# Tail of the last phase: the token-major mean of squares and its root on one two-column PSUM tile, the regrouped final transposes, and the output stores

A Trainium2 kernel in Tile, reviewed for correctness before it was run.

## The reference

~~~python
import math
import jax, jax.numpy as jnp
from jax import lax
import numpy as np
D_MODEL = 2048
BATCH = 1
SEQ = 1024
DEPTH = 1
D_MIX = D_MODEL
SB_HEADS = 8
SB_HEAD_DIM = 128
SB_WIDTH = SB_HEADS * SB_HEAD_DIM
DF_HEADS = 8
DF_QK_DIM = 64
DF_V_DIM = 2 * DF_QK_DIM
DF_WIDTH = DF_HEADS * DF_V_DIM
ROPE_DIM = DF_QK_DIM // 4
ROPE_THETA = 500000.0
PLE_DIM = 256
Q_BLOCK = 128
NORM_EPS = 1e-6
SUBLN_EPS = 1e-5
LAMBDA_STD = 0.1
IN_SIZES = (SB_WIDTH, SB_WIDTH, SB_WIDTH, SB_WIDTH,
            DF_HEADS * 2 * DF_QK_DIM, DF_HEADS * 2 * DF_QK_DIM,
            DF_WIDTH, DF_WIDTH)
IN_COLS = sum(IN_SIZES)
kernel_name = "hybrid_stickbreak_diffattn_ple"
def rmsnorm(x, g, eps=NORM_EPS):
    xf = x.astype(jnp.float32)
    y = xf * lax.rsqrt(jnp.mean(xf * xf, axis=-1, keepdims=True) + eps)
    return (y * g.astype(jnp.float32)).astype(x.dtype)
def partial_rope(x, pos):
    half = ROPE_DIM // 2
    inv_freq = ROPE_THETA ** (-jnp.arange(0, ROPE_DIM, 2, dtype=jnp.float32) / ROPE_DIM)
    ang = pos.astype(jnp.float32)[:, None] * inv_freq[None, :]
    cos = jnp.cos(ang)[:, None, None, :].astype(x.dtype)
    sin = jnp.sin(ang)[:, None, None, :].astype(x.dtype)
    x1 = x[..., :half]
    x2 = x[..., half:ROPE_DIM]
    rot = jnp.concatenate([x1 * cos - x2 * sin, x2 * cos + x1 * sin], axis=-1)
    return jnp.concatenate([rot, x[..., ROPE_DIM:]], axis=-1)
def stick_breaking_attention(q, k, v):
    B, S, H, Dh = q.shape
    nb = S // Q_BLOCK
    scale = Dh ** -0.5
    kpos = jnp.arange(S)
    qb = q.reshape(B, nb, Q_BLOCK, H, Dh).transpose(1, 0, 2, 3, 4)
    def block(args):
        qi, bi = args
        z = jnp.einsum('bqhd,bkhd->bhqk', qi, k).astype(jnp.float32) * scale
        qpos = bi * Q_BLOCK + jnp.arange(Q_BLOCK)
        mask = kpos[None, :] < qpos[:, None]
        log_not_beta = jnp.where(mask, -jax.nn.softplus(z), 0.0)
        later = lax.cumsum(log_not_beta, axis=3, reverse=True) - log_not_beta
        w = jnp.where(mask, jnp.exp(jax.nn.log_sigmoid(z) + later), 0.0)
        return jnp.einsum('bhqk,bkhd->bqhd', w.astype(v.dtype), v)
    out = lax.map(block, (qb, jnp.arange(nb)))
    return out.transpose(1, 0, 2, 3, 4).reshape(B, S, H, Dh)
def differential_attention(q, k, v, lam):
    B, S, H, _, dq = q.shape
    nb = S // Q_BLOCK
    scale = dq ** -0.5
    kpos = jnp.arange(S)
    qb = q.reshape(B, nb, Q_BLOCK, H, 2, dq).transpose(1, 0, 2, 3, 4, 5)
    def block(args):
        qi, bi = args
        s = jnp.einsum('bqhcd,bkhcd->bhcqk', qi, k).astype(jnp.float32) * scale
        qpos = bi * Q_BLOCK + jnp.arange(Q_BLOCK)
        mask = kpos[None, :] <= qpos[:, None]
        pr = jax.nn.softmax(jnp.where(mask, s, -jnp.inf), axis=-1)
        a = pr[:, :, 0] - lam * pr[:, :, 1]
        return jnp.einsum('bhqk,bkhd->bqhd', a.astype(v.dtype), v)
    out = lax.map(block, (qb, jnp.arange(nb)))
    return out.transpose(1, 0, 2, 3, 4).reshape(B, S, H, v.shape[-1])
def setup_inputs(seed: int = 0) -> dict:
    key = jax.random.key(seed)
    ks = jax.random.split(key, 16)
    f32 = jnp.float32
    nrm = lambda k, shape, scale: jax.random.normal(k, shape, f32) * scale
    return {
        "x": nrm(ks[0], (BATCH, SEQ, D_MODEL), 1.0),
        "p": nrm(ks[1], (DEPTH, BATCH, SEQ, PLE_DIM), 1.0),
        "norm_mix_g": 1.0 + nrm(ks[2], (DEPTH, D_MODEL), 0.02),
        "w_in": nrm(ks[3], (DEPTH, D_MODEL, IN_COLS), D_MODEL ** -0.5),
        "lambda_q1": nrm(ks[4], (DEPTH, DF_QK_DIM), LAMBDA_STD),
        "lambda_k1": nrm(ks[5], (DEPTH, DF_QK_DIM), LAMBDA_STD),
        "lambda_q2": nrm(ks[6], (DEPTH, DF_QK_DIM), LAMBDA_STD),
        "lambda_k2": nrm(ks[7], (DEPTH, DF_QK_DIM), LAMBDA_STD),
        "subln_g": 1.0 + nrm(ks[8], (DEPTH, DF_V_DIM), 0.02),
        "w_out": nrm(ks[9], (DEPTH, D_MIX, D_MODEL), D_MIX ** -0.5),
        "norm_ple_g": 1.0 + nrm(ks[10], (DEPTH, D_MODEL), 0.02),
        "w_ple_gate": nrm(ks[11], (DEPTH, D_MODEL, D_MODEL), D_MODEL ** -0.5),
        "w_ple_proj": nrm(ks[12], (DEPTH, PLE_DIM, D_MODEL), PLE_DIM ** -0.5),
        "norm_final_g": 1.0 + nrm(ks[13], (D_MODEL,), 0.02),
    }
def reference(x, p, norm_mix_g, w_in, lambda_q1, lambda_k1, lambda_q2, lambda_k2, subln_g,
              w_out, norm_ple_g, w_ple_gate, w_ple_proj, norm_final_g):
    B, S, _ = x.shape
    pos = jnp.arange(S)
    split_at = [int(v) for v in np.cumsum(IN_SIZES)[:-1]]
    h = x
    for i in range(DEPTH):
        lambda_init = 0.8 - 0.6 * math.exp(-0.3 * i)
        hn = rmsnorm(h, norm_mix_g[i])
        proj = hn @ w_in[i]
        sb_q, sb_k, sb_v, sb_g, df_q, df_k, df_v, df_g = jnp.split(proj, split_at, axis=-1)
        sb_shape = (B, S, SB_HEADS, SB_HEAD_DIM)
        sb_out = stick_breaking_attention(sb_q.reshape(sb_shape), sb_k.reshape(sb_shape),
                                          sb_v.reshape(sb_shape)).reshape(B, S, SB_WIDTH)
        qk_shape = (B, S, DF_HEADS, 2, DF_QK_DIM)
        dq = partial_rope(df_q.reshape(qk_shape), pos)
        dk = partial_rope(df_k.reshape(qk_shape), pos)
        lam = (jnp.exp(jnp.sum(lambda_q1[i] * lambda_k1[i]).astype(jnp.float32))
               - jnp.exp(jnp.sum(lambda_q2[i] * lambda_k2[i]).astype(jnp.float32))
               + lambda_init)
        df_out = differential_attention(dq, dk, df_v.reshape(B, S, DF_HEADS, DF_V_DIM), lam)
        df_out = rmsnorm(df_out, subln_g[i], SUBLN_EPS) * (1.0 - lambda_init)
        df_out = df_out.reshape(B, S, DF_WIDTH)
        mixed = jnp.concatenate([sb_out * jax.nn.silu(sb_g), df_out * jax.nn.silu(df_g)], axis=-1)
        h = h + mixed @ w_out[i]
        gate = jax.nn.sigmoid(rmsnorm(h, norm_ple_g[i]) @ w_ple_gate[i])
        h = h + gate * (p[i] @ w_ple_proj[i])
    return rmsnorm(h, norm_final_g)
_drawn_inputs = setup_inputs
def setup_inputs(seed=0):
    import zlib
    import numpy as np
    out = dict(_drawn_inputs(seed))
    spreads = {}
    factors = {'norm_mix_g': 3.93,
     'lambda_k1': 6.312,
     'lambda_q2': 6.707,
     'subln_g': 69.371,
     'norm_ple_g': 200.0,
     'norm_final_g': 21.283,
     'p': 3.172,
     'w_ple_gate': 4.517,
     'w_ple_proj': 3.175}
    for name, (base, spread) in spreads.items():
        noise = np.random.default_rng([zlib.crc32(name.encode()), seed]).standard_normal(out[name].shape)
        drawn = base * np.exp(spread * noise) if base else spread * noise
        out[name] = __import__('jax').numpy.asarray(drawn.astype(out[name].dtype))
    for name, factor in factors.items():
        out[name] = (out[name] * factor).astype(out[name].dtype)
    return out
~~~

## The kernel before

This version passed the check below.

Parts that the change does not touch are left out, as marked.

~~~python
import math
from collections import deque
from contextlib import ExitStack
from functools import partial
import numpy as np
import concourse.bass as bass
import concourse.tile as tile
from concourse import mybir
from concourse import bacc as _bacc
from concourse.bass_utils import run_bass_kernel_spmd
F32 = mybir.dt.float32
F32R = mybir.dt.float32r
BF16 = mybir.dt.bfloat16
AF = mybir.ActivationFunctionType
ALU = mybir.AluOpType
AX = mybir.AxisListType
P = 128
D = 2048
S = 1024
HALF = 512
NK = D // P
H = 8
SB_SCALE = 128.0 ** -0.5
DF_SCALE = 64.0 ** -0.5
ORDER = [hd for j in range(8) for hd in (H + j, j)]
NVG = 2 * H
EARLY = ORDER[-2:]
KT = [2 * pc + k2 + 8 * kh for pc in range(4) for k2 in range(2) for kh in range(2)]
EPS = 1e-6
SUB_EPS = 1e-5
PRIO = 300
GVT = 1, 2, 3, 4, 5, 6, 7, 8, 14, 15, 16, 17
GLAT = {'S4': 4, 'S1': 4, 'S2': 4}
TICK = {
# ... lines 35 to 55 left out
NEG = -1.0e30
# ... lines 57 to 59 left out
def _body(ctx, nc, tc, ap):
    PSUM = bass.MemoryType.PSUM
    const = ctx.enter_context(tc.tile_pool(name="const", bufs=1))
    xp = ctx.enter_context(tc.tile_pool(name="xp", bufs=1))
    wp = ctx.enter_context(tc.tile_pool(name="wp", bufs=2))
    ev = ctx.enter_context(tc.tile_pool(name="ev", bufs=1))
    pp = ctx.enter_context(tc.tile_pool(name="pp", bufs=2, space=PSUM))
    dram = ctx.enter_context(tc.tile_pool(name="dram", bufs=1, space=bass.MemoryType.DRAM))
    V, G, A, T = nc.vector, nc.gpsimd, nc.scalar, nc.tensor
    gvec = const.tile([P, 3, NK], F32, name="gvec", tag="gvec")
    A.dma_start(gvec, ap["gvec"])
    ident = const.tile([P, P], F32, name="ident", tag="ident")
    masks = const.tile([P, P], BF16, name="masks", tag="masks")
    subg = const.tile([P, 1], F32, name="subg", tag="subg")
    lamv = ev.tile([P, 4, 64], F32, name="lamv", tag="sm", bufs=5)
    onesr = const.tile([P, P], F32R, name="onesr", tag="onesr")
    ones = onesr.bitcast(F32)
    G.memset(ones, 1.0 / P)
    eps6 = const.tile([P, 1], F32, name="eps6", tag="eps6")
    G.memset(eps6, EPS)
    eps5 = const.tile([P, 1], F32, name="eps5", tag="eps5")
    G.memset(eps5, SUB_EPS)
    lsum = const.tile([P, 2], F32, name="lsum", tag="lsum")
    lam = const.tile([P, 1], F32, name="lam", tag="lam")
    LOGS, SIGS = "natural_log_exp_and_others", "sigmoid_and_others"
# ... lines 85 to 94 left out
    lastadd, lastx, lastw, lastsig = [None], [None], [None], [None]
    def rstd_from(ms, scale, eps_t, eps, out, t):
        A.activation(out, ms, AF.Ln, bias=eps_t[:, 0:1], scale=scale)
        A.activation(out, out, AF.Exp, scale=-0.5)
# ... lines 99 to 101 left out
    class SumSq:
        def __init__(self, pool, tag, bufs=1, sq=("sq", 2)):
            self.sq = sq
            self.acc = pool.tile([P, HALF], F32, name="ssq", tag=tag, bufs=bufs)
            self.first = True
            self.tail = []
        def add(self, t, eng=G):
# ... lines 109 to 111 left out
            else:
                s = ev.tile([P, HALF], F32, name="sq", tag=self.sq[0], bufs=self.sq[1])
                A.activation(s, t, AF.Square)
                lastadd[0] = eng.tensor_tensor(self.acc, self.acc, s, op=ALU.add)
        def add_last(self, ts):
            for t in ts:
                s = ev.tile([P, HALF], F32, name="sq", tag="sq", bufs=2)
                A.activation(s, t, AF.Square)
                self.tail.append(s)
        def rstd(self, pool, tag):
            ps = pp.tile([P, HALF], F32, name="ssps", tag="t")
# ... lines 123 to 126 left out
            out = pool.tile([P, HALF], F32, name="rstd", tag=tag, bufs=1)
            rstd_from(ps, 1.0 / NK, eps6, EPS, out, self.acc)
            return out
    def split_scaled(kt, src, gcol, place=None):
        place = kt if place is None else place
        h = xp.tile([P, HALF], F32R, name=f"xh{kt}", tag=f"xh{place}")
        l = xp.tile([P, HALF], F32R, name=f"xl{kt}", tag=f"xl{place}")
# ... lines 134 to 140 left out
    def wraw_of(wsrc, pc):
        raw = wp.tile([P, 2, 2, 2, P], F32, name="wraw", tag="wraw", bufs=2)
        nc.sync.dma_start(raw, wsrc[pc])
        return raw
    def wprep(wsrc, pc, half, hd, by_halves=False, raw=None):
        loaded = raw is not None
        if not loaded:
            raw = wp.tile([P, 2, 2, 2, P], F32, name="wraw", tag="wraw", bufs=2)
        hi = wp.tile([P, 2, 2, 2, P], F32R, name="whi", tag="whi")
        lo = wp.tile([P, 2, 2, 2, P], F32R, name="wlo", tag="wlo")
# ... lines 151 to 204 left out
    wlo_d = dram.tile([2 * H, 4, P, 2, 2, 2, P], F32R, name="wlo_d", tag="wlo_d")
    wout_d = dram.tile([8, 2, 2, P, HALF], F32R, name="wout_d", tag="wout_d")
    stream = Stream()
    side = Side()
    def unit(X, acc=None, mid=None):
        if acc is None:
            acc = [pp.tile([P, HALF], F32, name=f"acc{c}", tag="acc", bufs=2) for c in range(2)]
# ... lines 212 to 226 left out
    mixed_d = dram.tile([2, NK, P, HALF], F32, name="mixed_d", tag="mixed_d")
    comb_d = dram.tile([2, 4, 4, P, HALF], F32, name="comb_d", tag="comb_d")
    xcomb_d = dram.tile([4, 4, P, HALF], F32, name="xcomb_d", tag="xcomb_d")
    vgpart_d = dram.tile([NVG, P, HALF], F32, name="vgpart_d", tag="vgpart_d")
    vg_d = dram.tile([2, 2, NVG, P, HALF], F32, name="vg_d", tag="vg_d")
    h_d = dram.tile([2, NK, P, HALF], F32, name="h_d", tag="h_d")
    part_d = dram.tile([8, P, HALF], F32, name="part_d", tag="part_d")
    half_d = dram.tile([2, NK, P, HALF], F32, name="half_d", tag="half_d")
    k_d = dram.tile([2 * H, P, 2 * HALF], F32R, name="k_d", tag="k_d")
    kl_d = dram.tile([H, P, HALF], F32R, name="kl_d", tag="kl_d")
    v_d = dram.tile([2 * H, P, 2 * HALF], F32R, name="v_d", tag="v_d")
    KA = [[(H + 4 * ph + i, 4 * ph + i) for i in range(4)] for ph in range(2)]
    def mixed(half, hd, t):
# ... lines 240 to 243 left out
        if half == 1:
            n = ev.tile([P, HALF], F32, name="neg", tag="xt", bufs=4)
# ... lines 246 to 259 left out
    def attention(at, pz, half, hd, q, qz, K, KL, VV, sg, vg, rcol):
# ... lines 261 to 265 left out
        def row_block(nm, rb):
            if rb == 3:
                return at.tile([P, S], F32, name=nm, tag="qz")
            return at.tile([P, S], F32, name=nm, tag="bt", bufs=3)
# ... lines 270 to 272 left out
        def scores(c, rb):
            z = pz.tile([P, S], F32, name="z", tag="z")
# ... lines 275 to 293 left out
            def masked():
                mask = masks
                if rb == 3:
                    zm = ev.tile([P, P], F32, name="zm", tag="zm", bufs=1)
# ... lines 298 to 302 left out
        def weights(rb, c):
# ... lines 304 to 306 left out
            if sb:
                def one():
                    pt = at.tile([P, S], F32, name="pt", tag="pt")
# ... lines 310 to 324 left out
            def top():
                mx = at.tile([P, 1], F32, name="mx", tag="mx", bufs=8)
# ... lines 327 to 332 left out
            def one(mx):
                et = at.tile([P, S], F32, name="et", tag="pt") if c else row_block("et", rb)
                if c == 0:
                    es[rb, 2] = at.tile([P, 2], F32, name="l", tag="l", bufs=8)
# ... lines 337 to 353 left out
        def values():
            if sb:
                vps = pz.tile([P, 8, P], F32, name="vps", tag="z")[:, 0:4, :]
            else:
                vps = pp.tile([P, 4, P], F32, name="vps", tag="t")
            for j in range(4):
                T.transpose(vps[:, j, :], vg[0][:, j * P:(j + 1) * P], ident)
            v = at.tile([P, 2, 4, P], F32R, name="v", tag="v")
# ... lines 362 to 368 left out
        def turn(pr, g):
            g0 = 2 * (pr + g)
            tp = pp.tile([P, 2, 2 * P], F32, name="tp", tag="t")
# ... lines 372 to 376 left out
            wh = at.tile([P, 2, 2 * P], F32R, name="awh", tag="awh")
            wl = at.tile([P, 2, 2 * P], F32R, name="awl", tag="awl")
            with tc.high_priority(offset=PRIO if sb else 0):
                parts(pr, g, tp, wh, wl)
        def parts(pr, g, tp, wh, wl):
            lead = None
            o = slice(0, 2)
            if g == 0:
                lead = at.tile([P, 2, P], F32R, name="lead", tag="lead")
# ... lines 386 to 399 left out
        def mix(pr, g):
            if g == 0:
                avs[pr] = pp.tile([P, 4, P], F32, name="av", tag="t")
# ... lines 403 to 419 left out
            if sb:
                sm = ev.tile([P, 2, P], F32, name="sm", tag="sm", bufs=5)
            else:
                if pr == 0:
                    avs["both"] = ev.tile([P, 4, P], F32, name="avb", tag="ssq")
# ... lines 425 to 436 left out
            def squared():
                both = avs["both"].rearrange("p a b -> p (a b)")
                sq = ev.tile([P, HALF], F32, name="sqv", tag="xt", bufs=4)
                A.activation(sq, both, AF.Square)
                V.scalar_tensor_tensor(sg, both, subg[:, 0:1], sg, op0=ALU.mult, op1=ALU.mult)
                sqh = ev.tile([P, HALF], F32R, name="sqh", tag="xt", bufs=4)
                A.copy(sqh, sq)
                sqs[0] = both, sq, sqh
            def low():
                both, sq, sqh = sqs[0]
                sql = ev.tile([P, HALF], F32R, name="sql", tag="xt", bufs=4)
# ... lines 448 to 451 left out
        def norm():
            rs_, t, sqh, sql = sqs[0]
            msq = pp.tile([P, HALF], F32, name="msq", tag="t")
# ... lines 455 to 495 left out
    with tc.tile_pool(name="at", bufs=2) as at, tc.tile_pool(name="pz", bufs=2, space=PSUM) as pz:
        SWAP = [i + 8 if i < 8 else i - 8 if i < 16 else i for i in range(32)]
        BUFS = {"cs": 1, "bt": 3}
        man = tc.manual_schedule(engines={T.engine})
        man.__enter__()
        PLACE = {
# ... lines 502 to 509 left out
        WRING = [("wp", "whi"), ("at", "bt"), ("wp", "wlo"), ("at", "bt"), ("wp", "whi"), ("at", "bt"), ("wp", "wlo"),
                 ("at", "st"), ("at", "cs"), ("at", "st")]
        def ftile():
            return ev.tile([P, HALF], F32, name="hc", tag="f", bufs=4)
        class Seven:
# ... lines 515 to 523 left out
            def places(self, place, nm):
                where, t = place
                if where == "x":
                    hi = xp.tile([P, HALF], F32R, name=f"c{nm}h", tag=f"xh{t}")
                    lo = xp.tile([P, HALF], F32R, name=f"c{nm}l", tag=f"xl{t}")
                    return hi, lo
                hl = at.tile([P, 2, HALF], F32R, name=f"c{nm}", tag=t, bufs=2)
# ... lines 531 to 557 left out
            def load(self, u, parts=((0, slice(0, 4 * P)), (1, slice(0, 4 * P))), between=None):
                raw = wp.tile([P, 2, 4 * P], F32, name="wraw", tag="wraw", bufs=2)
                hi = wp.tile([P, 2, 4 * P], F32R, name="wfh", tag="whi")
                lo = wp.tile([P, 2, 4 * P], F32R, name="wfl", tag="wlo")
# ... lines 562 to 573 left out
            def begin(self):
                rawt = [wp.tile([P, 2, 4 * P], F32, name="wraw", tag="wraw", bufs=2) for _ in range(2)]
                self.B = {11: rawt[0][:, 0], 12: rawt[0][:, 1], 21: rawt[1][:, 0], 22: rawt[1][:, 1]}
                self.b22 = ev.tile([P, 4 * P], F32, name="b22", tag="ssq")
# ... lines 578 to 595 left out
            def diff(self, nm, tag, a, b):
                t = at.tile([P, 4 * P], F32, name=nm, tag=tag)
# ... lines 598 to 617 left out
            def whigh(self):
# ... lines 619 to 624 left out
                if pool == "wp":
                    t = wp.tile([P, 2, 4 * P], F32R, name="wpr", tag=tag)
                else:
                    t = at.tile([P, 2, 4 * P], F32R, name="wpr", tag=tag, bufs=BUFS.get(tag, 2))
# ... lines 629 to 686 left out
        gneg = ev.tile([P, NK], F32, name="gneg", tag="zm", bufs=1)
        KX = [[(KT[8 + i], KT[12 + i]) for i in range(4)], [(KT[i], KT[4 + i]) for i in range(4)]]
# ... lines 689 to 692 left out
        raw1 = [at.tile([P, 2, HALF], F32, name="x1", tag=t, bufs=BUFS.get(t, 2)) for t in ("bt", "bt", "bt", "st")]
        raw2 = [at.tile([P, 2, HALF], F32, name="x2", tag=t, bufs=BUFS.get(t, 2)) for t in ("cs", "st")]
        raw2 = [[t[:, 0, :], t[:, 1, :]] for t in raw2] + [[ev.tile([P, HALF], F32, name="xt", tag="xt", bufs=4) for _ in range(2)] for _ in range(2)]
# ... lines 696 to 723 left out
        warm = pp.tile([P, HALF], F32, name="warm", tag="t")
# ... lines 725 to 755 left out
        for u in range(0, NVG, 2):
            aa = [pp.tile([P, HALF], F32, name="pa", tag="acc", bufs=2) for _ in range(2)]
            for i in range(2):
# ... lines 759 to 772 left out
                else:
                    s1s[i] = ev.tile([P, HALF], F32, name="s1", tag="sq", bufs=2)
# ... lines 775 to 803 left out
        def visit(i):
            ka, kb = KX[1][i]
            t = {(hf, c): ev.tile([P, HALF], F32, name="xv", tag="xt", bufs=4) for hf in range(2) for c in range(2)}
# ... lines 807 to 824 left out
        def spare():
            if not spares:
                t = at.tile([P, 2, HALF], F32, name="spare", tag="qz")
# ... lines 828 to 840 left out
        ssa = [ev.tile([P, HALF], F32, name="ssa", tag=f"rstd{hf}", bufs=1) for hf in range(2)]
# ... lines 842 to 856 left out
        def load_x1(i):
            kt = KT[8 + i]
            hi = xp.tile([P, HALF], F32R, name=f"xh{kt}", tag=f"xh{kt}")
            lo = xp.tile([P, HALF], F32R, name=f"xl{kt}", tag=f"xl{kt}")
# ... lines 861 to 883 left out
        def chore(slot):
# ... lines 885 to 889 left out
            if slot % 3 == 0 and chores and slot >= TICK["chore"][0] and not TICK["chore"][1] <= slot < TICK["chore"][2]:
                src, hi_d, lo_d = chores.popleft()
                raw = ev.tile([P, HALF], F32, name="craw", tag="xt", bufs=4)
                nc.sync.dma_start(raw, src)
                work.append((raw, hi_d, lo_d))
            elif slot % 3 == 2 and work:
                raw, hi_d, lo_d = work.pop()
                hi, lo = [ev.tile([P, HALF], F32R, name=nm, tag="xt", bufs=4) for nm in ("chi", "clo")]
# ... lines 898 to 901 left out
        prod = gv.prod
        def rest_of(st_, first):
            u, ph, b, c, s1, u2 = st_
            nm, o_, t, hf, blk = ("A22", b, s1, 0, 0) if first else ("S4", c, u2, 1, 1)
# ... lines 906 to 911 left out
        for ph in range(2):
            for u in range(NVG):
                last = ph == 1 and u == NVG - 1
                early = ph == 0 and u in s1s
                s1 = s1s.pop(u) if early else ev.tile([P, HALF], F32, name="s1", tag="sq", bufs=2)
                if ph:
                    a = pp.tile([P, HALF], F32, name="pa", tag="acc", bufs=2)
# ... lines 919 to 924 left out
                if ph == 0 and u % 3 == 0 and u < NVG - 1:
                    b, c = [pp.tile([P, HALF], F32, name="pb", tag="acc", bufs=2) for _ in range(2)]
                else:
                    b = pz.tile([P, 2, HALF], F32, name="pbc", tag="z")[:, 0, :]
                    c = pp.tile([P, HALF], F32, name="pc", tag="t")
                prod(u, ph, "S2", b, True)
                u2 = at.tile([P, HALF], F32, name="u2", tag="sg", bufs=3)
# ... lines 932 to 939 left out
                def p3():
                    prod(u, ph, "S3", b, False)
                    u3 = at.tile([P, HALF], F32, name="u3", tag="sg", bufs=3)
                    V.tensor_tensor(u3, b, s1, op=ALU.add)
                    return u3
                if ph:
                    rest_of(prev, False)
                    if last:
                        u3 = p3()
                        c = pz.tile([P, 2, HALF], F32, name="pc", tag="z")[:, 0, :]
# ... lines 950 to 979 left out
        def norms():
            t = ev.tile([P, HALF], F32, name="ssq", tag="ssq")
            for hf in (1, 0):
                ps = pp.tile([P, HALF], F32, name="ssps", tag="t")
# ... lines 984 to 990 left out
        def rcol_of(hf):
            ps = pp.tile([P, 4], F32, name="rcps", tag="t")
# ... lines 993 to 998 left out
        def rope_of(hf):
            cs = at.tile([P, 2, HALF], F32, name="cs", tag="cs", bufs=1)
# ... lines 1001 to 1004 left out
        for hf in range(2):
            rcols[hf] = const.tile([P, 2, 4], F32, name=f"rcol{hf}", tag=f"rcol{hf}")
        wide.append(ev.tile([P, S], BF16, name="wide", tag="sq", bufs=2))
        G.memset(wide[0][:, P:], 0.0)
        G.dma_start(wide[0][:, 0:P], ap["masks"][:, 1, :])
        wide.append(at.tile([P, 5 * P], F32, name="wide3", tag="st"))
        G.memset(wide[1], 0.0)
        X0 = {}
        def load_x0(kt):
            hi = xp.tile([P, HALF], F32R, name=f"xh{kt}", tag=f"xh{kt}")
            lo = xp.tile([P, HALF], F32R, name=f"xl{kt}", tag=f"xl{kt}")
# ... lines 1016 to 1022 left out
        tw_d = dram.tile([8, 2, P, 2, HALF], F32, name="tw_d", tag="tw_d")
        hcomb_d = dram.tile([4, 8, P, HALF], F32, name="hcomb_d", tag="hcomb_d")
        q_d = dram.tile([8, 2, P, HALF], F32, name="q_d", tag="q_d")
        sq_d = dram.tile([3, 2, P, HALF], F32, name="sq_d", tag="sq_d")
        SUMS = "S1", "S2", "S3", "S4"
        def load_operand(ph, nm, i, eng=nc.sync):
            hi, lo = op.places(("at", "qz") if ph == 0 and nm == "A22" and i > 1 else PLACE[nm][i], nm)
            a, b = KA[ph][i]
# ... lines 1031 to 1035 left out
        XP = [("x", kt) for kt in KT]
        AT = [("at", t) for t in ("q", "k", "k2", "v2", "v", "pt", "pt", "q", "k", "k2", "v2", "v")]
        GPLACE = {"A11": XP[0:4] + AT[4:8], "A12": XP[4:12], "S2": AT[0:4] + AT[8:12], "S1": XP[12:16] + AT[4:8], "S4": XP[4:12],
                  "S3": XP[0:4] + AT[0:4], "A22": XP[12:16] + XP[8:12]}
        NEXT = {"A11": [("A11", 0, 4)], "S3": [("A11", 4, 3)], "S1": [("A12", 0, 4)], "A22": [("A12", 4, 3)]}
        GNEXT = {("A11", 1): [("S1", 4)], ("A12", 0): [("S4", 0)], ("A12", 1): [("S4", 4)],
                 ("S2", 1): [("S3", 4)], ("S1", 1): [("A22", 0)], ("S4", 1): [("A22", 4)]}
        ssh = {}
        def gate_operand(nm, i, eng):
            hi, lo = op.places(GPLACE[nm][i], "g" + nm)
            src = {"A11": h_d[1, i], "A12": h_d[1, i + 8], "A22": h_d[0, i + 8]}.get(nm)
# ... lines 1047 to 1056 left out
            return partial(op.split, "g" + nm, i, hi, lo, gain, apart=True)
        def gate_loads(nm, i0, n=4, eng=nc.sync):
            e = [(op.slot + (3 if nm in ("A11", "A12") else GLAT.get(nm, 2)), gate_operand(nm, i0 + j, eng)) for j in range(n)]
            if nm == "A11" and i0 > 3:
# ... lines 1061 to 1069 left out
        def row_squares(hf, o):
            t = ev.tile([P, HALF], F32, name="rsq", tag=f"rstd{place[0]}", bufs=1)
# ... lines 1072 to 1110 left out
        def weights_first(u, t0, pool, tags):
            def load():
                hl = [pool.tile([P, 2, 4 * P], F32R, name=f"wf{nm}", tag=t, bufs=2) for nm, t in zip(("hi", "lo"), tags)]
# ... lines 1114 to 1134 left out
        qzt = at.tile([P, 2, HALF], F32R, name="qz", tag="qz")
        G.memset(qzt.bitcast(F32), 0.0)
        for half in (1, 0):
            X = X0 if half == 0 else X1
            for hd in ORDER:
                sb = hd < H
                seam = ("mid_" if half else "end_") if hd in ORDER[-2:] else ""
                def f32t(nm):
                    return ev.tile([P, HALF], F32, name=nm, tag="f", bufs=4)
# ... lines 1144 to 1160 left out
                sg = at.tile([P, HALF], F32, name="sg", tag="sg", bufs=3)
# ... lines 1162 to 1167 left out
                acc = [pp.tile([P, HALF], F32, name=f"acc{c}", tag="acc", bufs=2) for c in range(2)]
                if sb:
                    def taken(c, acc=acc, qk=qk, rstd=rstd, store_k=store_k):
                        if c == 0:
                            t = at.tile([P, 2, HALF], F32R, name="q", tag="q")
                            f = f32t("qk")
                            A.copy(f, acc[c])
                        else:
                            t = at.tile([P, 2, HALF + P], F32R, name="k", tag="k")
# ... lines 1177 to 1191 left out
                else:
                    def taken(c, acc=acc, qk=qk, store_k=store_k, cs=cs):
                        f, sw = f32t("qk"), f32t("sw")
                        if c == 0:
                            t = at.tile([P, 2, HALF], F32R, name="q", tag="q")
                            other = qk["qz"] = qzt
                        else:
                            t = at.tile([P, 2, HALF + P], F32R, name="k", tag="k")
                            other = qk["kl"] = at.tile([P, 2, HALF], F32R, name="kl", tag="st")
# ... lines 1201 to 1231 left out
                K = [k]
                VV = []
                if half == 0:
                    k2 = at.tile([P, 2, HALF], F32R, name="k2", tag="k2")
                    v2 = at.tile([P, 2, 4, P], F32R, name="v2", tag="v2")
# ... lines 1237 to 1256 left out
        for u in range(0, 8, 2):
            for nm in ("A11", "A12"):
                if nm == "A11":
                    aa = []
                for i in range(2):
                    if nm == "A11":
                        aa.append(pp.tile([P, HALF], F32, name="pa", tag="acc", bufs=2))
                    product(u + i, 0, nm, aa[i], nm == "A11", tick=True)
                    n = 2 * u + i + 2 * (nm == "A12")
                    o = ev.tile([P, HALF], F32, name="hc", tag="xt", bufs=4) if n < 9 else ftile()
# ... lines 1267 to 1269 left out
                    else:
                        nc.sync.dma_start(part_d[u + i], o)
                        if u == 4:
                            s1s[i] = ev.tile([P, HALF], F32, name="s1", tag="sq", bufs=2)
                            nc.sync.dma_start(s1s[i], part_d[i])
        op.ticks = True
        gneg = ev.tile([P, NK], F32, name="gneg", tag="zm", bufs=1)
# ... lines 1277 to 1281 left out
        def first_load(u, nm, ks):
            if u < 8:
                if u == 7 and nm == "A12":
                    t = at.tile([P, 4 * P], F32, name="wraw1", tag="awl")
                else:
                    if (u, ks) == (0, 0):
                        first[nm] = wp.tile([P, 2, 4 * P], F32, name="wraw", tag="wraw", bufs=2)
# ... lines 1289 to 1291 left out
            if ks and (u == 7 and nm == "A12" or u == 8 and nm == "A11"):
                first.pop(nm)
                w = wp.tile([P, 2, 4 * P], F32, name="wraw", tag="wraw", bufs=2)
# ... lines 1295 to 1297 left out
        def last_load(u, nm):
            if u < 8:
                w = wp.tile([P, 2, 4 * P], F32, name="wraw", tag="wraw", bufs=2)
# ... lines 1301 to 1308 left out
        def second_places():
            for n, (ks, b) in enumerate((ks, b) for ks in range(2) for b in (12, 11, 22, 21)):
                raws[1, ks, b] = xp.tile([P, 4 * P], F32, name="wraw3", tag=f"x{'hl'[n % 2]}{KT[n // 2]}")
                second_load(1, ks, b)
        def second_diffs(u, ks):
            b11, b12, b21, b22 = [raws[u % 2, ks, b] for b in (11, 12, 21, 22)]
            V.tensor_tensor(b11, b12, b11, op=ALU.subtract)
            t2 = at.tile([P, 4 * P], F32, name="T2", tag="awl")
# ... lines 1317 to 1364 left out
        hrows = {}
        def rest_of(st_, first):
            u, ph, b, c, s1, u2, hq = st_
            nm, o_, t, hf, ch = ("A22", b, s1, 0, u) if first else ("S4", c, u2, 1, u + 8)
# ... lines 1369 to 1381 left out
        def embedding_load(half, tag):
            for k in range(2):
                praw = ev.tile([P, HALF], F32, name="praw", tag=tag, bufs=4)
# ... lines 1385 to 1387 left out
        def embedding(half):
            ph, pl = [at.tile([P, 2, HALF], F32R, name=nm, tag="qz") for nm in ("ph", "pl")]
# ... lines 1390 to 1395 left out
        def plew_load(u, c):
            if u < 8:
                pws[u, c] = ev.tile([P, 2, P], F32, name="pw", tag="sm", bufs=5)
                nc.sync.dma_start(pws[u, c], ap["w_pp"][u][:, :, c, :])
        def plew(u, c, tag="awh"):
            if u < 8:
                wr = pws.pop((u, c))
                w = at.tile([P, 2, 2, P], F32R, name="pwhl", tag=tag)
# ... lines 1404 to 1413 left out
        for ph in range(2):
            for u in range(8):
                r = {}
                for e in ((1, u + 8), (1, u), (0, u + 8), (0, u)) if ph else ():
                    r[e] = ev.tile([P, HALF], F32, name="hr", tag="xt", bufs=4)
                    nc.sync.dma_start(r[e], h_d[e])
                early = ph == 0 and u in s1s
                s1 = s1s.pop(u) if early else ev.tile([P, HALF], F32, name="s1", tag="sq", bufs=2)
                if ph:
                    a = pp.tile([P, HALF], F32, name="pa", tag="acc", bufs=2)
                    prod(u, ph, "A11", a, True)
                    A.copy(s1, a)
                    if prev:
                        rest_of(prev, True)
                elif not early:
                    nc.sync.dma_start(s1, part_d[u])
                last = ph == 1 and u == 7
                if ph == 0 and u % 3 == 0:
                    b, c = [pp.tile([P, HALF], F32, name="pb", tag="acc", bufs=2) for _ in range(2)]
                else:
                    b = pz.tile([P, 2, HALF], F32, name="pbc", tag="z")[:, 0, :]
                    c = pp.tile([P, HALF], F32, name="pc", tag="t")
                hq = at.tile([P, 2, HALF], F32, name="hq", tag="qz") if ph else None
                prod(u, ph, "S2", b, True)
                u2 = at.tile([P, HALF], F32, name="u2", tag="sg", bufs=3)
# ... lines 1439 to 1454 left out
                def p3():
                    prod(u, ph, "S3", b, False)
                    u3 = at.tile([P, HALF], F32, name="u3", tag="sg", bufs=3)
# ... lines 1458 to 1461 left out
                if last:
                    u3 = p3()
                    c = pz.tile([P, 2, HALF], F32, name="pc", tag="z")[:, 0, :]
# ... lines 1465 to 1483 left out
        for b in (12, 11, 22, 21):
            raws[0, 0, b] = ev.tile([P, 4 * P], F32, name="wraw2", tag="xt", bufs=4)
        def gprod(u, nm, o, start):
            for ks in range(2):
                wh, wl = op.wq.pop((u, "g" + nm, ks))
                for k in range(4):
                    xh, xl = op.XC["g" + nm, 4 * ks + k]
                    w = slice(k * P, k * P + P)
                    T.matmul(o, wh[:, w], xh, start=start and ks + k == 0, stop=False, skip_group_check=True)
                    T.matmul(o, wh[:, w], xl, start=False, stop=False, skip_group_check=True)
                    T.matmul(o, wl[:, w], xh, start=False, stop=ks == 1 and k == 3, skip_group_check=True)
                if u == 7:
                    for e in GNEXT.get((nm, ks), ()):
                        gate_loads(*e)
                op.step()
        def norm(tiles):
            out = tiles[0]
            ps = pp.tile([P, HALF], F32, name="ssps", tag="t")
            T.matmul(ps, ones, out, start=True, stop=True)
            def roots():
                A.preload_act_table_set("natural_log_exp_and_others")
                A.activation(out, ps, AF.Ln, bias=eps6[:, 0:1], scale=1.0 / NK)
                A.activation(out, out, AF.Exp, scale=-0.5)
            def step():
                t = at.tile([P, HALF], F32, name="nt", tag="sg", bufs=3)
                V.scalar_tensor_tensor(t, ps, EPS * NK, out, op0=ALU.add, op1=ALU.mult)
                V.scalar_tensor_tensor(t, t, -0.5 / NK, out, op0=ALU.mult, op1=ALU.mult)
                V.scalar_tensor_tensor(out, t, 1.5, out, op0=ALU.add, op1=ALU.mult)
            op.soon.extend([(op.slot + 1, roots), (op.slot + 2, step)])
        def load_sums(half, tags):
            r = []
            for i, (pool, tag, n) in enumerate(tags):
                r.append(pool.tile([P, HALF], F32, name="sums", tag=tag, bufs=n))
# ... lines 1517 to 1535 left out
        def p1(u):
            if u % 4 > 1:
                pa[u] = pz.tile([P, 2, HALF], F32, name="paz", tag="z")[:, 0, :]
            else:
                pa[u] = pp.tile([P, HALF], F32, name="pa", tag="acc", bufs=2)
            gprod(u, "A11", pa[u], True)
            s1 = ev.tile([P, HALF], F32, name="s1", tag="sq", bufs=2)
# ... lines 1543 to 1547 left out
        def normed(u):
            o = normed1[u] = at.tile([P, HALF], F32, name="o", tag="sg", bufs=3)
            V.tensor_tensor(o, pa[u], ssh[1], op=ALU.mult)
        def gate1(u):
            z = pp.tile([P, HALF], F32, name="z", tag="t")
            ple(1, u, 0, z)
            plew_load(*((u + 2, 0) if u < 6 else (u - 6, 1)))
            if u not in normed1:
                normed(u)
            gating1(u, 0, normed1[u], z)
# ... lines 1558 to 1580 left out
        normed(1)
        gate_loads("S2", 0, eng=A)
        p1(4)
        gate1(1)
        gate_loads("S2", 4, eng=A)
        p2(3)
        gate1(2)
        gate_loads("S1", 0, eng=A)
        p1(5)
        gate1(3)
# ... lines 1591 to 1604 left out
        def p6(u):
            if u > 7:
                return
            w = ev.tile([P, HALF], F32, name="s1", tag="sq", bufs=2)
            op.lastw = nc.sync.dma_start(w, part_d[u])
            b = pp.tile([P, HALF], F32, name="pb", tag="acc", bufs=2)
# ... lines 1611 to 1613 left out
            parts2[u] = pz.tile([P, 2, HALF], F32, name="pc", tag="z")[:, 0, :], w
# ... lines 1615 to 1620 left out
        def p3(u):
            c, w = parts2.pop(u)
            gprod(u, "S4", c, False)
            z = pp.tile([P, HALF], F32, name="z", tag="t")
            ple(1, u, 1, z)
            o = at.tile([P, HALF], F32, name="o", tag="sg", bufs=3)
# ... lines 1627 to 1653 left out
        HP = "k", "k2", "v2", "v", "v", "pt", "pt", "q"
        def load_h(u):
            if u < 8:
                hpair[u] = at.tile([P, 2, HALF], F32, name="h0", tag=HP[u], bufs=BUFS.get(HP[u], 2))
                nc.sync.dma_start(hpair[u], h_d[0].rearrange("(a k) p t -> k p a t", a=2)[u])
        def load_q(u):
            r = []
            for i in range(2):
                r.append(xp.tile([P, HALF], F32, name="qt", tag=f"x{'hl'[i]}{KT[4 + u % 4]}"))
# ... lines 1663 to 1670 left out
        s2 = ev.tile([P, HALF], F32, name="s2", tag="ssq")
        more = deque()
        Q = HALF // 2
        TQ = [slice(0, Q), slice(Q, HALF)]
        flat = ap["out"].rearrange("a b -> (a b)")
        out_f = flat[0:D * (S - Q)].rearrange("(f t) -> f t", t=S - Q)
        out_t = flat[D * (S - Q):D * S].rearrange("(t f) -> t f", f=D)
        def final(r, u):
            t = hpair[u][:, :, TQ[0]]
# ... lines 1680 to 1692 left out
        def gating0(u, c, o, z):
# ... lines 1694 to 1698 left out
            def squared():
                if u == 0 and c == 1:
                    A.activation(s2, t, AF.Square)
                else:
                    A.activation(o, t, AF.Square)
                    op.soon.append((op.slot + 1, lambda: V.tensor_tensor(s2, s2, o, op=ALU.add)))
                A.activation(t, t, AF.Copy, scale=gvec[:, 2, u + 8 * c:u + 8 * c + 1])
            op.soon.extend([(op.slot + 1, lambda: A.activation(o, o, AF.Sigmoid)), (op.slot + 2, gate), (op.slot + 3, squared)])
        zs, bs = {}, {}
        def begin(u):
            bs[u] = pp.tile([P, HALF], F32, name="pb", tag="acc", bufs=2)
# ... lines 1710 to 1712 left out
            zs[u] = pz.tile([P, 2, HALF], F32, name="ple", tag="z")[:, 0, :]
            z = pp.tile([P, HALF], F32, name="z1", tag="t")
# ... lines 1715 to 1748 left out
        W = {(u, nm, ks): op.wq.pop((u, "g" + nm, ks)) for u in (6, 7) for nm in ("S3", "A22") for ks in range(2)}
        z = {u: pz.tile([P, 2, HALF], F32, name="ple", tag="z") for u in (6, 7)}
        b, sqs, ms = {}, {}, {}
        def partly(u, nm, tq, between=None):
            if nm == "S3":
                b[u] = pp.tile([P, Q], F32, name="pbq", tag="acc", bufs=2)
            o, ts = b[u], TQ[tq]
            for ks in range(2):
# ... lines 1757 to 1759 left out
                for k in range(4):
                    xh, xl = op.XC["g" + nm, 4 * ks + k]
                    w = slice(k * P, k * P + P)
                    first = nm == "S3" and ks + k == 0
                    T.matmul(o, wh[:, w], xh[:, ts], start=first, stop=False, skip_group_check=True)
                    T.matmul(o, wh[:, w], xl[:, ts], start=False, stop=False, skip_group_check=True)
                    T.matmul(o, wl[:, w], xh[:, ts], start=False, stop=ks == 1 and k == 3, skip_group_check=True)
        def begun(u, c, tq):
            ts = TQ[tq]
# ... lines 1769 to 1779 left out
        def squared(u, c, tq):
            t = hpair[u][:, c, TQ[tq]]
            s = sqs[u, c, tq] = ev.tile([P, Q], F32, name="sq", tag="sm", bufs=5)
# ... lines 1783 to 1786 left out
        def gained(u, c, tq):
            t = hpair[u][:, c, TQ[tq]]
            A.activation(qs[u][c][:, TQ[1]] if tq else t, t, AF.Copy, scale=gvec[:, 2, u + 8 * c:u + 8 * c + 1])
        def mean(*es):
            ms[0] = pp.tile([P, Q], F32, name="ssps", tag="t")
            T.matmul(ms[0], ones, s2[:, TQ[0]], start=True, stop=False)
            for e in es:
                T.matmul(ms[0], ones, sqs.pop(e + (0,)), start=False, stop=e == (7, 0))
        def mean_t(*es):
            for j in range(2):
                if (1, j) not in ms:
                    ms[1, j] = pp.tile([P, 1], F32, name="ssps", tag="t")
                    T.matmul(ms[1, j], s2[:, Q + j * P:Q + j * P + P], ones[:, 0:1], start=True, stop=False)
                for e in es:
                    T.matmul(ms[1, j], sqs[e + (1,)][:, j * P:j * P + P], ones[:, 0:1], start=False, stop=e == (7, 0))
        def tables(nm):
            A.preload_act_table_set(nm)
        r = ev.tile([P, HALF], F32, name="r2", tag="rstd1", bufs=1)
        rt = ev.tile([P, HALF], F32, name="r3", tag="sq", bufs=2)
        r0, rq, rn = r[:, TQ[0]], r[:, Q:Q + 2], rt[:, Q:Q + 2]
        def root():
            rstd_from(ms[0], 1.0 / NK, eps6, EPS, r0, rt[:, TQ[0]])
        def root_t():
            for j in range(2):
                A.activation(rq[:, j:j + 1], ms[1, j], AF.Ln, bias=eps6[:, 0:1], scale=1.0 / NK)
            A.activation(rq, rq, AF.Exp, scale=-0.5)
            for j in range(2):
                V.scalar_tensor_tensor(rn[:, j:j + 1], ms[1, j], EPS * NK, rq[:, j:j + 1], op0=ALU.add, op1=ALU.mult)
            V.scalar_tensor_tensor(rn, rn, -0.5 / NK, rq, op0=ALU.mult, op1=ALU.mult)
            V.scalar_tensor_tensor(rq, rn, 1.5, rq, op0=ALU.add, op1=ALU.mult)
        def finals(*us):
            for u in us:
                final(r0, u)
        BLOCKS = [[(u, 0) for u in range(4)], [(u, 1) for u in range(4)],
                  [(4, 0), (5, 0), (4, 1), (5, 1)], [(6, 0), (7, 0), (6, 1), (7, 1)]]
        def turned(ps, k, j):
            for i, (u, c) in enumerate(BLOCKS[k]):
                src = qs[u][c] if u > 5 else hpair[u][:, c, :]
                T.transpose(ps[:, i * P:i * P + P], src[:, Q + j * P:Q + j * P + P], ident)
        def leave(ps, o, j, eng):
            if eng is A:
                A.activation(o, ps, AF.Copy, scale=rq[:, j:j + 1])
            else:
                V.tensor_scalar(o, ps, rq[:, j:j + 1], None, op0=ALU.mult)
        def out_of(f, n, j):
            return out_t[j * P:j * P + P, :].rearrange("t (c f) -> t c f", c=2)[:, :, f * P:f * P + n * P]
# ... lines 1833 to 1893 left out
        zA = pz.tile([P, 2, HALF], F32, name="oz", tag="z")
        ps = [pp.tile([P, HALF], F32, name="oa", tag="acc", bufs=2) for _ in range(2)]
# ... lines 1896 to 1905 left out
        zB = pz.tile([P, 2, HALF], F32, name="oz", tag="z")
        for j in range(2):
            turned(zB[:, j, :], 2, j)
        root_t()
        for j in range(2):
            o = wp.tile([P, 2, HALF], F32, name="ow", tag="wraw", bufs=2)
            leave(zA[:, j, :], o[:, 0, :], j, A)
            leave(ps[j], o[:, 1, :], j, V)
            nc.sync.dma_start(out_of(0, 4, j), o)
        pt_ = [pp.tile([P, HALF], F32, name="ot", tag="t") for _ in range(2)]
        for j in range(2):
            turned(pt_[j], 3, j)
        for k, t in ((2, [zB[:, j, :] for j in range(2)]), (3, pt_)):
            for j in range(2):
                o = ftile()
                leave(t[j], o, j, (A, V)[j])
                nc.sync.dma_start(out_of(2 * k, 2, j), o.rearrange("t (c f) -> t c f", c=2))
        man2.__exit__(None, None, None)
        man.__exit__(None, None, None)
def _layout(x, p, norm_mix_g, w_in, lambda_q1, lambda_k1, lambda_q2, lambda_k2, subln_g,
# ... lines 1926 to 1930 left out
    a["w_in"] = c(w_in[0].reshape(2, 4, 2, P, 2, 2, 2, 8, P).transpose(4, 7, 5, 1, 3, 2, 0, 6, 8)[:, :, 0].reshape(16, 4, P, 2, 2, 2, P))
    wv = w_in[0].reshape(NK, P, 2, 2, 2, 8, P)[:, :, :, 1]
    a["w_vg"] = c(wv[KT[8:] + KT[:8]].reshape(2, 2, 4, P, 2, 2, 8, P).transpose(4, 6, 0, 1, 3, 5, 2, 7).reshape(16, 2, 2, P, 2, 4 * P))
    a["w_out"] = c(w_out[0].reshape(2, 2, 4, P, 2, 8, P)[::-1].transpose(5, 1, 0, 3, 4, 2, 6).reshape(8, 2, 2, P, 2, 4 * P))
    a["w_gate"] = c(w_ple_gate[0].reshape(2, 2, 4, P, 2, 8, P).transpose(5, 1, 0, 3, 4, 2, 6).reshape(8, 2, 2, P, 2, 4 * P))
    a["w_pp"] = c(w_ple_proj[0].reshape(2, P, 2, 8, P).transpose(3, 1, 0, 2, 4))
    a["gvec"] = c(np.stack([g.reshape(NK, P).T for g in (norm_mix_g[0], norm_ple_g[0], norm_final_g)], axis=1))
    a["subg"] = c(subln_g.reshape(P, 1))
    a["lamv"] = c(np.broadcast_to(np.stack([lambda_q1[0], lambda_k1[0], lambda_q2[0], lambda_k2[0]])[None], (P, 4, 64)))
# ... lines 1940 to 1959 left out
def kernel(**inputs):
    arrays = _layout(**{k: np.asarray(v) for k, v in inputs.items()})
    nc = _bacc.Bacc("TRN2", target_bir_lowering=False, num_devices=1, dynamic_dma_scratch_size=4096)
    aps = {k: nc.dram_tensor(k, v.shape, mybir.dt.from_np(v.dtype), kind="ExternalInput").ap() for k, v in arrays.items()}
    aps["out"] = nc.dram_tensor("out_0_dram", (D, S), F32, kind="ExternalOutput").ap()
    with tile.TileContext(nc, schedule_with_timeline_sim=True) as tc:
        build(nc, tc, aps)
    if not nc.is_finalized():
        nc.finalize()
    r = run_bass_kernel_spmd(nc, [arrays], core_ids=[0])
# ... lines 1970 to 1975 left out
~~~

## The change

The tail of the kernel computes the final RMS scale for the last 256 token columns of half 0 with tokens on partitions, then transposes, scales and stores those rows. The change puts both 128-token sums side by side in one [P, 2] PSUM tile, so the logarithm and the first correction step each take one instruction instead of two, and one PSUM slot is freed. It also regroups the last two transpose blocks so that each covers 512 adjacent features of one half of the model width, which makes each remaining store a contiguous run per token. One of those stores moves to the ScalarE queue to shorten the end.

~~~diff
--- before.py
+++ after.py
@@ -1792,34 +1792,35 @@
             T.matmul(ms[0], ones, s2[:, TQ[0]], start=True, stop=False)
             for e in es:
                 T.matmul(ms[0], ones, sqs.pop(e + (0,)), start=False, stop=e == (7, 0))
         def mean_t(*es):
+            first = 1 not in ms
+            if first:
+                ms[1] = pp.tile([P, 2], F32, name="ssps", tag="t")
             for j in range(2):
-                if (1, j) not in ms:
-                    ms[1, j] = pp.tile([P, 1], F32, name="ssps", tag="t")
-                    T.matmul(ms[1, j], s2[:, Q + j * P:Q + j * P + P], ones[:, 0:1], start=True, stop=False)
+                o = ms[1][:, j:j + 1]
+                if first:
+                    T.matmul(o, s2[:, Q + j * P:Q + j * P + P], ones[:, 0:1], start=True, stop=False, skip_group_check=True)
                 for e in es:
-                    T.matmul(ms[1, j], sqs[e + (1,)][:, j * P:j * P + P], ones[:, 0:1], start=False, stop=e == (7, 0))
+                    T.matmul(o, sqs[e + (1,)][:, j * P:j * P + P], ones[:, 0:1], start=False, stop=e == (7, 0), skip_group_check=True)
         def tables(nm):
             A.preload_act_table_set(nm)
         r = ev.tile([P, HALF], F32, name="r2", tag="rstd1", bufs=1)
         rt = ev.tile([P, HALF], F32, name="r3", tag="sq", bufs=2)
         r0, rq, rn = r[:, TQ[0]], r[:, Q:Q + 2], rt[:, Q:Q + 2]
         def root():
             rstd_from(ms[0], 1.0 / NK, eps6, EPS, r0, rt[:, TQ[0]])
         def root_t():
-            for j in range(2):
-                A.activation(rq[:, j:j + 1], ms[1, j], AF.Ln, bias=eps6[:, 0:1], scale=1.0 / NK)
+            A.activation(rq, ms[1], AF.Ln, bias=eps6[:, 0:1], scale=1.0 / NK)
             A.activation(rq, rq, AF.Exp, scale=-0.5)
-            for j in range(2):
-                V.scalar_tensor_tensor(rn[:, j:j + 1], ms[1, j], EPS * NK, rq[:, j:j + 1], op0=ALU.add, op1=ALU.mult)
+            V.scalar_tensor_tensor(rn, ms[1], EPS * NK, rq, op0=ALU.add, op1=ALU.mult)
             V.scalar_tensor_tensor(rn, rn, -0.5 / NK, rq, op0=ALU.mult, op1=ALU.mult)
             V.scalar_tensor_tensor(rq, rn, 1.5, rq, op0=ALU.add, op1=ALU.mult)
         def finals(*us):
             for u in us:
                 final(r0, u)
         BLOCKS = [[(u, 0) for u in range(4)], [(u, 1) for u in range(4)],
-                  [(4, 0), (5, 0), (4, 1), (5, 1)], [(6, 0), (7, 0), (6, 1), (7, 1)]]
+                  [(u, 1) for u in range(4, 8)], [(u, 0) for u in range(4, 8)]]
         def turned(ps, k, j):
             for i, (u, c) in enumerate(BLOCKS[k]):
                 src = qs[u][c] if u > 5 else hpair[u][:, c, :]
                 T.transpose(ps[:, i * P:i * P + P], src[:, Q + j * P:Q + j * P + P], ident)
@@ -1827,10 +1828,11 @@
             if eng is A:
                 A.activation(o, ps, AF.Copy, scale=rq[:, j:j + 1])
             else:
                 V.tensor_scalar(o, ps, rq[:, j:j + 1], None, op0=ALU.mult)
-        def out_of(f, n, j):
-            return out_t[j * P:j * P + P, :].rearrange("t (c f) -> t c f", c=2)[:, :, f * P:f * P + n * P]
+        def out_of(k, j):
+            f = (0, D // 2, D // 2 + HALF, HALF)[k]
+            return out_t[j * P:j * P + P, f:f + HALF]
         partly(6, "S3", 0)
         for c in (1, 0):
             ple(0, 6, c, z[6][:, c, :])
         begun(6, 1, 0)
@@ -1910,17 +1912,17 @@
         for j in range(2):
             o = wp.tile([P, 2, HALF], F32, name="ow", tag="wraw", bufs=2)
             leave(zA[:, j, :], o[:, 0, :], j, A)
             leave(ps[j], o[:, 1, :], j, V)
-            nc.sync.dma_start(out_of(0, 4, j), o)
+            nc.sync.dma_start(out_t[j * P:j * P + P, :].rearrange("t (c f) -> t c f", c=2)[:, :, 0:HALF], o)
         pt_ = [pp.tile([P, HALF], F32, name="ot", tag="t") for _ in range(2)]
         for j in range(2):
             turned(pt_[j], 3, j)
-        for k, t in ((2, [zB[:, j, :] for j in range(2)]), (3, pt_)):
-            for j in range(2):
+        for j in range(2):
+            for k, t, eng in ((2, zB[:, j, :], A), (3, pt_[j], V)):
                 o = ftile()
-                leave(t[j], o, j, (A, V)[j])
-                nc.sync.dma_start(out_of(2 * k, 2, j), o.rearrange("t (c f) -> t c f", c=2))
+                leave(t, o, j, eng)
+                (A if k == 2 and j == 1 else nc.sync).dma_start(out_of(k, j), o)
         man2.__exit__(None, None, None)
         man.__exit__(None, None, None)
 def _layout(x, p, norm_mix_g, w_in, lambda_q1, lambda_k1, lambda_q2, lambda_k2, subln_g,
             w_out, norm_ple_g, w_ple_gate, w_ple_proj, norm_final_g):
~~~

## The check

The check is the build for the chip, then a run in the instruction-level simulator with its race detector on. The run must end, and the outputs must be finite and agree with the reference within bounds. The ways it can end:

A. it passes
B. a data race: two accesses to the same memory (SBUF, PSUM or DRAM) that nothing orders, a PSUM bank conflict among them
C. a semaphore race: a wait that different increments can meet, or an increment or clear that is not ordered with a wait and can change what the wait sees
D. deadlock or hang: instructions wait on each other for ever, whether the build finds the cycle, the simulator stops, or the run times out
E. NaN or inf turns up in an output or on the way
F. wrong values: finite, but they differ from the reference by more than the check allows
G. a read of memory that was never written or still holds another tile's data, or an access out of bounds
H. the build refuses the kernel: no space, an operand or instruction that the hardware rules do not allow, or a check of the builder such as low-precision accumulation
I. the chip stops the program with an error

## The review, before the run

**PSUM accumulation in `mean_t` (highest risk).** Before the change, each token block had its own tile, `ms[1, j] = pp.tile([P, 1], ...)`. PSUM tiles are padded to a bank, so the two accumulation groups sat in different banks. Now both are columns of one `ms[1] = pp.tile([P, 2], ...)`, in the same bank and the same four quadrants.

Each column still opens with `start=True`. The Trainium skill's PSUM page says that such a matmul clears the written-bits of the whole 2 KiB bank over the quadrants it writes, without touching data. A later matmul without the flag overwrites wherever the bit is clear.

Whether this matters depends on the number of calls. The calls are in lines left out, but three things point to more than one:
- The old guard `if (1, j) not in ms` and the new `first = 1 not in ms` only make sense for repeated calls. `mean`, by contrast, allocates without a guard.
- `stop=e == (7, 0)` closes the group only when the last square arrives.
- `skip_group_check=True` is newly added. With one call ending in (7, 0), column 0 would close before column 1 opens, so nothing would need silencing.

Trace with two calls:
1. First call, j=0: `start=True` writes s2's sum to column 0 and sets its bit. The first `es` add to it.
2. First call, j=1: `start=True` on column 1 clears the bits of the whole bank, column 0 included. Column 0 keeps its data with its bit clear. Column 1 then accumulates correctly.
3. Second call, j=0: the first `start=False` matmul finds column 0's bit clear and overwrites. The s2 sum and the earlier squares are lost.
4. Second call, j=1: the bit is set, so it accumulates correctly.

s2 holds 12 of the 16 feature tiles (u = 0..5, both c). If the second call brings two tiles, column 0 ends with about 2/16 of the sum, and `rq[:, 0:1]` is about √8 ≈ 2.8 times too large. With only (7, 0) left it is 4 times too large.

`leave` multiplies the whole j=0 block by that scale, so 128 output tokens come out finite but badly scaled. The correction step uses the same `ms[1]`, so it refines toward the wrong root. Setting the flag only for j=0 of the first call would be sound, since column 1's first matmul would then find a clear bit and overwrite.

**Ordering on `ms[1]`.** TensorE writes it, then ScalarE `Ln` and VectorE read it. Tile tracks these accesses, so there is no race or bank conflict.

**PSUM slots.** Tag "t" has two slots. `mean_t` now needs one where it needed two, and the `pt_` pair comes after `root_t`. No new cycle appears.

**Root arithmetic.** `rq`, `rn` and `ms[1]` are all [P, 2], and the `scalar_tensor_tensor` has one PSUM input. This is safe.

**Blocks against features.** Feature tile index is u + 8c. Block 2, (4..7, 1), is features 1536..2047. Block 3, (4..7, 0), is 512..1023. `out_of` gives `D // 2 + HALF` = 1536 and `HALF` = 512. Blocks 0 and 1 go to 0..511 and 1024..1535 through the rearranged store. The row is covered once, with matching shapes.

**Earlier use of (6, 1) and (7, 1).** Block 2 now reads `qs[6][1]` and `qs[7][1]` before `root_t`. No `op.step` or `gained` is visible between the zB transposes and the end, so those writes are traced earlier and Tile orders them.

**Output tiles and queues.** Four `ftile()` tiles use the four "f" slots, as before. The one store on the ScalarE queue writes a region disjoint from the others, so it needs no order.

**Hardware rules.** [P, 1] PSUM outputs with a one-column moving operand were already accepted. The group check, which might have refused this, is switched off.

Least trusted: the `start=True` on column 1 while column 0's group is still open.

A 13%, B 2%, C 1%, D 3%, E 1%, F 75%, G 2%, H 3%, I 0%

Forecast: F.

## The result

The version gave wrong values.

~~~text
output 0 (1, 1024, 2048): relative error 6.561e-01 (under 2e-2 is asked for); farthest at (0, 701, 1260): 301.2689514160156 for 97.5721435546875
~~~

## Why

**The fault.** `mean_t` now puts both token sums in one tile, `ms[1] = pp.tile([P, 2], F32, name="ssps", tag="t")`. It still opens each column with its own flag: `T.matmul(o, s2[:, Q + j * P:Q + j * P + P], ones[:, 0:1], start=True, stop=False, skip_group_check=True)`. Before the change the columns were two tiles, each padded to a bank of its own.

The Trainium skill's page "PSUM — Partial Sum Buffer" states that a starting matmul clears the written-bits of the whole 2 KiB bank over the quadrants it writes. It leaves the data alone, and a later matmul without the flag overwrites where the bit is clear.

**Order of events with more than one call.**
1. First call, j=0: column 0 takes s2's sum and the first `es`, and its bit is set.
2. First call, j=1: `start=True` on column 1 clears column 0's bit, while its partial sum stays.
3. Next call, j=0: the first `start=False` matmul overwrites column 0, and later ones add. Everything from the first call is lost.
4. Next call, j=1: column 1's bit is set, so its sum is correct.

`root_t` then builds `rq[:, 0:1]` from the short sum. The correction step reads the same `ms[1]`, so it refines towards the wrong root. `leave` multiplies the j=0 rows by it.

**The message.** The printed element is too large by 301.27 / 97.57 = 3.088, whose square is 9.53. For that token the surviving sum was about 10.5% of the full one. Two of sixteen feature tiles would hold 12.5% on average, and one would hold 6.25%.

If the relative error is a ratio of norms, 128 of 1024 tokens scaled by √8 give √(1/8) × 1.83 ≈ 0.65, against the reported 0.656. One surviving tile would give about 1.06, and three about 0.46. On that reading, and if the whole error comes from this scale, two tiles survived and the rest of the sum was lost.

Feature 1260 is tile 9, which is u=1, c=1 and lies in block 1. The change left that block's membership and the region its store writes as they were, so the regrouping cannot explain this element. The scale can.

Token 701 fits j=0 if tokens run in reverse, because column 1023 − 701 = 322 lies in 256..383 of half 0. Half 1 runs first with only `K = [k]`, so half 0 does hold the later tokens. The host lines that fix the order within a half are left out.

**Repair.** None is shown. The smallest is `start=j == 0` on the first matmul of each column in `mean_t`, not run. The j=0 matmul writes all 128 partitions and clears the bank, so column 1's first matmul finds a clear bit and overwrites. Column 0 is never cleared again. Going back to two tiles would also keep the two sums in separate banks. That form passed before, but it would undo the joined `Ln` and correction.

`skip_group_check=True` does not cause the wrong sum. By its name it switches off a check on groups, and the version that passed uses it in `gprod`. The new `BLOCKS`, `out_of`, the store order and the store issued from `A` have nothing to do with the printed element.

**Not settled.** The calls of `mean_t` are left out, so it is not shown which two tiles survived or whether they came in one later call or two. The definition of the relative error is not shown. The regrouped blocks were not verified: this run failed, and no run without the fault is shown.

## On a chip

Yes. The Trainium skill's PSUM page reports, as measured on trn2, that a second starting matmul in the same bank and quadrants makes the first group's next matmul overwrite its partial sum, and that no error is raised. A chip would give the same kind of badly scaled rows with a clean status.

## The review in hindsight

The review named the cause and the letter. The step that decided it was the trace of two calls: "`start=True` on column 1 clears the bits of the whole bank, column 0 included", followed by the overwrite in the next call.

The calls were out of sight, and it inferred that there were several from the guard `first = 1 not in ms`, from `stop=e == (7, 0)` and from the new `skip_group_check=True`. The run bears that inference out, since a single call would have given right sums. Its estimate for two surviving tiles, "about √8 ≈ 2.8 times too large", agrees with the factor of 3.09 at the worst element and with the overall error.

It also worked out which features each block covers. That is what lets the printed element be placed in a block the change did not regroup.

It stated as fact that s2 holds twelve of the sixteen tiles, although some of the lines that fill s2 are left out. The forecast did not depend on that number.

## What to carry to other kernels

When separate PSUM tiles are merged into columns of one tile, list every matmul with `start=True` that lands in the bank, and check whether another column's sum will still be added to afterwards. While sums stay open across calls, only the first matmul issued into that bank and quadrant may carry the flag; the other columns' first matmuls then find clear bits and overwrite. A newly added `skip_group_check=True` is a reason to do this trace by hand. Here the fault raised no error and showed as finite wrong values.
